# A change to a kernel

A Trainium2 kernel in Tile. Each change is traced through the code before it is run; then its result is given, and at the end why.

## The inputs

From the reference program:

~~~python
D_MODEL = 1024
BATCH = 1
SEQ = 512
DEPTH = 1
GRID_W = 64
CTX_LEN = 256
N_MIX_GROUPS = 4
D_GROUP = D_MODEL // N_MIX_GROUPS
D_MIX = N_MIX_GROUPS * D_GROUP
A_HEADS = 4
A_QK = 32
A_V = D_GROUP // A_HEADS
Q_BLOCK = 128
ROPE_BASE = 10000.0
B_HEADS = 4
B_DIM = D_GROUP // B_HEADS
WIN_R = 8
WIN_C = 16
POOL_SIZES = (2, 4, 8, 16)
POOL_CH = D_GROUP // len(POOL_SIZES)
HY_CH = D_GROUP
HY_ORDER = 2
HY_SHORT = 3
HY_BANDS = 16
HY_EMB = 1 + 2 * HY_BANDS
HY_HIDDEN = 64
HY_SIN_FREQ = 1.0
HY_MIN_DECAY = math.log(1e-2) / 1.5
HY_MAX_DECAY = math.log(1e-2) / 0.3
D_IN = 2 * A_HEADS * 2 * A_QK + A_HEADS * A_V + 3 * B_HEADS * B_DIM + D_GROUP + (HY_ORDER + 1) * HY_CH
N_EXPERTS = 16
N_EXPERT_GROUPS = 4
TOPK_GROUPS = 1
TOP_K = 2
D_EXPERT = 512
EPS = 1e-6
F32 = jnp.float32
ATTN_HEADS = 8
KV_HEADS = 2
Q_PER_KV = ATTN_HEADS // KV_HEADS
HEAD_DIM = 64
D_ATTN = ATTN_HEADS * HEAD_DIM
D_KV = KV_HEADS * HEAD_DIM
WINDOW = 128
BLOCK = 128
NUM_BUCKETS = 32
D_SSM = 512
def setup_inputs(seed=0):
    out = dict(first_inputs(seed))
    for name, value in second_inputs(seed + 1).items():
        if name != "x":
            out[name + "_2"] = value
    return out
def setup_inputs(seed=0):
    import zlib
    import numpy as np
    out = dict(_drawn_inputs(seed))
    spreads = {}
    factors = {'a_lambda': 8.0,
     'b_rpb': 8.0,
     'norm_gain_2': 8.0,
     'b_gate_2': 8.0,
     'attn_sink_2': 8.0,
     'rel_bias_table_2': 3.624,
     'ssm_a_re_2': 64.0,
     'ssm_a_im_2': 47.6,
     'ssm_log_dt_2': 49.744,
     'ssm_b_re_2': 64.0,
     'ssm_b_im_2': 64.0,
     'ssm_c_re_2': 64.0,
     'ssm_c_im_2': 64.0,
     'b_glu_2': 39.57}
    for name, (base, spread) in spreads.items():
        noise = np.random.default_rng([zlib.crc32(name.encode()), seed]).standard_normal(out[name].shape)
        drawn = base * np.exp(spread * noise) if base else spread * noise
        out[name] = jnp.asarray(drawn.astype(out[name].dtype))
    for name, factor in factors.items():
        out[name] = (out[name] * factor).astype(out[name].dtype)
    return out
~~~

## The kernel

This version passes the check below. Parts that the changes do not touch are left out, as marked.

~~~python
import math
from contextlib import ExitStack
import concourse.bass as bass
import concourse.tile as tile
from concourse import mybir
from concourse._compat import with_exitstack
F32 = mybir.dt.float32
F32R = mybir.dt.float32r
BF16 = mybir.dt.bfloat16
I32 = mybir.dt.int32
AF = mybir.ActivationFunctionType
ALU = mybir.AluOpType
AX = mybir.AxisListType
PSUM = bass.MemoryType.PSUM
DRAM = bass.MemoryType.DRAM
P = 128
S = 512
# ... lines 18 to 37 left out
def _host(i):
# ... lines 39 to 47 left out
    a["vec"] = np.concatenate(vec, axis=1)
# ... lines 49 to 59 left out
    a["hy_b"] = np.stack([f("hy_f_b1")[0], f("hy_f_b2")[0]], axis=1)
# ... lines 61 to 72 left out
    a["w_in_2"] = np.concatenate([w[:, 1280 + sp], w[:, 512:768], w[:, hp], w[:, 768 + hp], w[:, 1792 + sp],
                                  w[:, 2304:]], axis=1)
# ... lines 75 to 82 left out
def _split(x):
    import numpy as np
    x = np.asarray(x, np.float32)
    hi = (x.view(np.uint32) & np.uint32(0xFFFFF000)).view(np.float32)
    return hi, x - hi
def _consts():
# ... lines 89 to 100 left out
    ang = np.concatenate([(t // 64)[:, None] * inv, (t % 64)[:, None] * inv], axis=1)
# ... lines 102 to 127 left out
    lo, hi = math.log(1e-2) / 1.5, math.log(1e-2) / 0.3
    deltas = np.abs(np.linspace(lo, hi, 256))
# ... lines 130 to 134 left out
    for g, wd in enumerate((2, 4, 8, 16)):
# ... lines 136 to 147 left out
    a["wmask"] = np.tile(np.where(inw, 0.0, -1e30)[:, ::-1].astype(f4), (2, 1))
# ... lines 149 to 203 left out
def tile_model(ctx: ExitStack, tc: tile.TileContext, A, out):
    nc = tc.nc
    V, SC, G, SY, TE = nc.vector, nc.scalar, nc.gpsimd, nc.sync, nc.tensor
    root = ctx.enter_context(tc.tile_pool(name="root", bufs=1, reuse_waits="tile"))
    strm = ctx.enter_context(tc.tile_pool(name="strm", bufs=NRAW, reuse_waits="tile"))
    dram = ctx.enter_context(tc.tile_pool(name="dram", bufs=1, space=DRAM))
# ... lines 210 to 221 left out
        (eng or V).tensor_tensor(o, a, b, op=ALU.subtract)
    def add(o, a, b, eng=None):
        return (eng or V).tensor_tensor(o, a, b, op=ALU.add)
    def mul(o, a, b, eng=None):
        (eng or V).tensor_tensor(o, a, b, op=ALU.mult)
    def split(src, hi, lo):
        SC.copy(hi, src)
        sub(lo, src, hi.bitcast(F32))
    def mm3(ps, lh, ll, rh, rl, start, stop):
        TE.matmul(ps, lh, rh, start=start, stop=False)
        TE.matmul(ps, lh, rl, start=False, stop=False)
        TE.matmul(ps, ll, rh, start=False, stop=stop)
# ... lines 234 to 236 left out
    def wpair(src, view):
        hi = wpool[-1].tile([P, 1024], F32R, tag="wh", name=nm("wh"))
        lo = wpool[-1].tile([P, 1024], F32R, tag="wl", name=nm("wl"))
        split(src, view(hi), view(lo))
        return view(hi), view(lo)
    def load_w(src, raw=None):
# ... lines 243 to 246 left out
        for h in range(2):
            hi, lo = wpair(raw[:, 1024 * h:1024 * h + 1024], lambda t: t)
            ws += [(hi[:, :512], lo[:, :512]), (hi[:, 512:], lo[:, 512:])]
        return ws
    def bf_stack(pool, src, rows, cols):
        st = pool.tile([P, cols], F32, name=nm("stk"))
# ... lines 253 to 285 left out
    big = ctx.enter_context(tc.tile_pool(name="big", bufs=1, reuse_waits="tile"))
# ... lines 287 to 292 left out
    def nm(s="t"):
        bn[0] += 1
        return f"{s}{bn[0]}"
    ph1 = ExitStack()
    hh = [slot(F32R, "p (k t) -> p k t", k=4) for _ in range(2)]
    hl = [slot(F32R, "p (k t) -> p k t", k=4) for _ in range(2)]
# ... lines 299 to 304 left out
    def ada_mm(kc, ps, raw, row=None, alone=False):
# ... lines 306 to 309 left out
    def ada_end(b, ps, bias, pt=None):
        G.memset(bias, 0.0)
        for j in range(4):
            c = b * 2048 + 512 * j
            SY.dma_start(bias[32 * j:32 * j + 2], A["ada_b"][0:1, c:c + 512].partition_broadcast(2).rearrange("p o f -> p (o f)"))
        add(bias, bias, ps[:, :512])
        if b:
            for j in range(4):
                SY.dma_start(modd[b - 1][j:j + 1], bias[32 * j:32 * j + 1])
            return
        for i in range(4):
            TE.transpose(pt[:, P * i:P * i + P], bias[:, P * i:P * i + P], ident)
        v = pt[:, :512].rearrange("p (i a h r) -> p a h i r", i=4, a=2, h=2)
# ... lines 323 to 328 left out
    def chain(*gens):
        for g in gens:
            yield from g
    def take(gen, n=1):
        for _ in range(n):
            next(gen, None)
    def drain(gen):
        for _ in gen:
            pass
# ... lines 338 to 350 left out
    def nyq_mm(ps, altc, vh, vl, alone):
        for n, (tt, v) in enumerate(((0, vh), (0, vl), (1, vh), (1, vl))):
# ... lines 353 to 356 left out
    wp1 = ExitStack()
    wpool.append(wp1.enter_context(tc.tile_pool(name="wp1", bufs=3, side="right", reuse_waits="tile")))
    with tc.tile_pool(name="pz", bufs=8, space=PSUM, reuse_waits="tile") as pz, \
            tc.tile_pool(name="fl", bufs=1, side="right", reuse_waits="tile") as fl, \
            tc.tile_pool(name="nrm", bufs=1, reuse_waits="tile") as nrm:
# ... lines 362 to 377 left out
        def ada_load(kc):
            araw.append(tbl_tile(0, F32).rearrange("p a b -> p (a b)") if kc % 3 == 2 else raw_tile())
# ... lines 380 to 403 left out
        for layer, w in ((0, fw1), (1, fw2)):
# ... lines 405 to 407 left out
            SC.activation(f, ps[0:64], AF.Identity, bias=fb[:, layer:layer + 1])
# ... lines 409 to 428 left out
        for i in range(6):
            jk = hl[i % 2][:, 0:2].rearrange("p k t -> p (k t)")
            SC.activation(jk, toks[i], AF.Square, accum_out=rs[:, i:i + 1])
        V.tensor_scalar(rs, rs, 1.0 / D, EPS, op0=ALU.mult, op1=ALU.add)
        SC.activation(rs, rs, AF.Sqrt)
        V.reciprocal(rs, rs)
# ... lines 435 to 437 left out
        sqs = [fl.tile([P, 2, 256], F32, name=nm("sqs")) for _ in range(2)]
# ... lines 439 to 450 left out
        def norm_gen():
# ... lines 452 to 456 left out
            for k in range(KC):
                for src, n, hi, lo, ab in ((xs, 4, hh[k // 4][:, k % 4], hl[k // 4][:, k % 4], AB1),
                                           (cx, 2, hch[:, k], hcl[:, k], AB1c)):
                    pt = bank0()
                    for i in range(n):
                        TE.transpose(pt[:, P * i:P * i + P], src[:, i, P * k:P * k + P], ident)
                    w = n * P
                    SC.activation(hi, pt[:, :w], AF.Identity, bias=ab[:, 1, k:k + 1], scale=ab[:, 0, k:k + 1])
                    f = fl.tile([P, 512], F32, tag="sinf" if n == 4 else "sink", name=nm("hf"))
                    V.scalar_tensor_tensor(f[:, :w], pt[:, :w], ab[:, 0, k:k + 1], hi.bitcast(F32),
                                           op0=ALU.mult, op1=ALU.subtract)
                    if n == 4:
                        V.tensor_scalar(lo, f[:, :w], ab[:, 1, k:k + 1], None, op0=ALU.add)
                    else:
                        SC.activation(lo, f[:, :w], AF.Identity, bias=ab[:, 1, k:k + 1])
                yield
        side = norm_gen()
        def rel_rows():
# ... lines 475 to 478 left out
            G.memset(rel[96:97], -1e30)
# ... lines 480 to 487 left out
        def filt_norms():
# ... lines 489 to 493 left out
            SC.activation(hyn[:, 4], nps[:, :4], AF.Sqrt, bias=epst, scale=0.5)
            mul(hyn[:, 5], hyn[:, 4], vec[:, V_HS:V_HS + 4])
            V.reciprocal(hyn[:, 4], hyn[:, 4])
# ... lines 497 to 508 left out
        fold = [fl.tile([P, 2, 2, 256], F32, name=nm("fold")) for _ in range(2)]
        phs = []
        def fold_filter(part, o):
            hl_ = slot(F32R) if o else fl.tile([P, 2048], F32R, tag="ph", name=nm("ph"))
            ph, pl = hl_.rearrange("p (a s t c) -> a p s t c", a=2, s=2, t=2)
            g = fold[o]
            for tt in (1, 0):
                add(g[:, 0, tt], filt[:, tt, o, part], filt[:, tt + 2, o, part])
                sub(g[:, 1, tt], filt[:, tt, o, part], filt[:, tt + 2, o, part])
                split(g[:, :, tt], ph[:, :, tt], pl[:, :, tt])
            phs.append((ph, pl))
        def spectrum(n, part, o, f2):
            ph, pl = phs[n]
            c0 = o * 512 + part * 256
            ko = fl.tile([P, 2, 256], F32, tag="ko", name=nm("ko"), bufs=2)
            for j in range(2):
                if n or f2:
                    take(side)
                ps = bank0()[:, :256]
                dft_mm(ps, tbls[part], part, 2 * f2 + j, ph, pl, dfx)
                SC.copy(ko[:, j], ps)
            dst = kspec[2 * f2:2 * f2 + 2, :, c0:c0 + 256].rearrange("f p c -> p f c")
            if f2 == 0 and part == 0:
                V.tensor_scalar_mul(ko[0:1, 0], ko[0:1, 0], 0.5)
                ps = bank0()[0:2, :256]
                nyq_mm(ps, altc, ph, pl, True)
# ... lines 535 to 543 left out
        for n, (part, o) in enumerate(steps):
            for f2 in range(2):
                spectrum(n, part, o, f2)
                if f2 == 0 and n < 3:
                    fold_filter(*steps[n + 1])
            if n < 2:
                (filt_norms, rel_rows)[n]()
        for _ in side:
            pass
    hys = ExitStack()
    hyp = hys.enter_context(tc.tile_pool(name="hyp", bufs=1, reuse_waits="tile"))
    hyu = hyp.tile([P, 6, 514], F32, name="hyu")
    pool_u = hyp.tile([P, 2, 544], F32, name="pool_u")
    G.memset(pool_u, 0.0)
    G.memset(hyu, 0.0)
    bones = const("bones", [P, P])
# ... lines 560 to 573 stand in the diff
            hi = hs[k // 4][:, k % 4] if isinstance(hs, list) else hs[:, k]
            lo = ls[k // 4][:, k % 4] if isinstance(ls, list) else ls[:, k]
            mm3(ps[:, :n], wh[:, k], wl[:, k], hi, lo, k == 0, k == KC - 1)
    w_in = A["w_in"]
    def t512(s):
        return tmp.tile([P, S], F32, tag="t512", name=nm(s), bufs=2)
    def qk_proj(his, los, col_k, col_q, roped, qscale, bank):
        late = []
        def rotate(ps, hi, lo):
            xr = t512("rx")
            SC.copy(xr, ps)
            def rest():
                p2 = pacc()
                TE.matmul(p2, perm, xr, start=True, stop=True)
# ... lines 588 to 591 left out
                split(xr, hi, lo)
            late.append(rest)
        for col, c0, isk in ((col_k, 0, True), (col_q, 768, False)):
            w = fm_chunk(w_in, col)
            for m in range(2):
                hi, lo = his[m][:, c0:c0 + S], los[m][:, c0:c0 + S]
# ... lines 598 to 601 left out
                if roped:
                    rotate(ps, hi, lo)
                elif isk:
                    split(ps, hi, lo)
                else:
                    xr = t512("rx")
                    SC.mul(xr, ps, qscale)
                    split(xr, hi, lo)
                if isk:
                    pc = bank()
                    proj(w[m], hch, hcl, pc, C)
                    split(pc[:, :C], his[m][:, S:768], los[m][:, S:768])
                yield
        return late
    def qk_tile(pool=tmp):
        return pool.tile([P, 1280], F32R, tag="qk", name=nm("qk"), bufs=4)
    stacks = []
    def stack_heads(hi, lo):
        for r0 in range(0, P, 32):
            t = qk_tile(qap if len(stacks) > 3 else tmp)
            r = slice(r0, r0 + 32)
            G.dma_start(t[0:32], hi[r])
            for o, k, q in ((32, hi, lo), (64, lo, hi)):
                G.dma_start(t[o:o + 32, :768], k[r, :768])
# ... lines 626 to 649 stand in the diff
        def load():
            if len(raws) < len(todo):
                b, kc = todo[len(raws)]
                raws.append(slot(F32))
                SY.dma_start(raws[-1], A["ada_w"][kc * P:(kc + 1) * P, b * 2048:(b + 1) * 2048])
        load()
        load()
        acc = None
        for i, (b, kc) in enumerate(todo):
            yield
            ps = pacc()
            ada_mm(0, ps, raws[i], kc, True)
            if kc == 0:
# ... lines 663 to 668 left out
    def ada_bias(b):
        bias = qap.tile([P, S], F32, tag="ab", name=nm("ab"))
        G.memset(bias, 0.0)
        for j in range(4):
            c = b * 2048 + 512 * j
            SY.dma_start(bias[32 * j:32 * j + 1], A["ada_b"][0:1, c:c + 512])
        return bias
    vt = tmp.tile([P, 6, 512], F32, name="vt")
    rps = ExitStack()
    with rps:
        rpool = rps.enter_context(tc.tile_pool(name="rp", bufs=1, reuse_waits="tile"))
# ... lines 680 to 683 left out
        qa = [[rpool.tile([P, 1280], F32R, name=nm("qa")) for _ in range(2)] for _ in range(2)]
        def qk_a():
            last = yield from qk_proj(*qa, 256, 0, True, 1.0, phalf)
# ... lines 687 to 689 left out
        take(qka, 5)
        stack = chain(*(stack_heads(hi, lo) for hi, lo in zip(*qa)))
        def v_proj(col, c0):
# ... lines 693 to 695 left out
            for h in range(2):
                hi, lo = wpair(raw[:, 1024 * h:1024 * h + 1024], lambda t: t)
                vw += [(hi[:, 256 * k:256 * k + 256], lo[:, 256 * k:256 * k + 256]) for k in range(4)]
# ... lines 699 to 709 left out
        for i, _ in enumerate(v_proj(512, 0)):
            if i == 0:
                drain(qka)
            take(stack, 1)
        for _ in v_proj(1280, 256):
            take(stack, 1)
    def hy_proj():
        for ch in range(4):
            w = fm_chunk(w_in, 1536 + 256 * ch)
            for m in range(2):
                ps = pacc()
                proj(w[m], hh, hl, ps, S)
                if ch == 0:
                    SC.copy(pool_u[:, m, 16:528], ps)
                else:
                    SC.copy(hyu[:, 2 * (ch - 1) + m, 1:513], ps)
                yield
# ... lines 727 to 730 left out
    lam = root.tile([P, 4], F32, name="lam")
# ... lines 732 to 734 left out
    V.tensor_reduce(lam[:, 0:2], lp, axis=AX.X, op=ALU.add)
    SC.activation(lam[:, 0:2], lam[:, 0:2], AF.Exp)
    sub(lam[:, 2:3], lam[:, 1:2], lam[:, 0:1])
    V.tensor_scalar_add(lam[:, 3:4], lam[:, 2:3], -LAM_INIT)
    subg = root.tile([P, 1], F32, name="subg")
    V.tensor_scalar_mul(subg, vec[:, V_SUB:V_SUB + 1], 1.0 - LAM_INIT)
    scale_a = 32.0 ** -0.5
    def transpose_p(ap_, p):
        at = ap_.tile([P, 6, P], F32, tag="at", name=nm("at"), bufs=4)
        for a, n in ((0, 4), (4, 2)):
            pt = pacc()
            for k in range(n):
                TE.transpose(pt[:, k * P:k * P + P], p[:, (a + k) * P:(a + k) * P + P], ident)
            SC.copy(at[:, a:a + n].rearrange("p k q -> p (k q)"), pt[:, :n * P])
        return at
    def attn_out(pair, qt, ats, col0, o):
        po = pacc()
        for kt in range(6):
            for j in range(2):
                TE.matmul(po[64 * j:64 * j + 64, :P], vt[:, kt, col0 + (2 * pair + j) * 64:][:, :64],
                          ats[j][:, kt], start=(kt == 0), stop=(kt == 5))
        V.tensor_copy(o[:, qt * P:qt * P + P], po[:, :P])
    wmask = tmp.tile([P, 64], F32, name="wmask")
    SY.dma_start(wmask, A["wmask"])
    qb = []
    def qk_b():
        qb.extend([qk_tile() for _ in range(2)] for _ in range(2))
        yield from qk_proj(*qb, 1024, 768, False, 0.125, pacc)
    def norm_a(pair, o):
        sq = t512("sqA")
        mul(sq, o, o)
        p2 = pacc()
        TE.matmul(p2, bones, sq, start=True, stop=True)
        SC.activation(sq, p2, AF.Sqrt, bias=epst)
# ... lines 769 to 809 stand in the diff
                SY.dma_start(T2[t][64 * hf:64 * hf + 64, h, hf:15 + hf],
                             bass.AP(tensor=rpd.tensor, offset=rpd.offset + (2 * t + h) * 15 * P,
                                     ap=[[1, 64], [P, 15], [1, 64]]))
        for r, a, b in ((slice(0, P), 1, 15), (slice(0, 64), 0, 1), (slice(64, P), 15, 16)):
# ... lines 814 to 819 stand in the diff
        SY.dma_start(icnt, A["icnt"])
        wbd = plp.tile([P, 2, P], F32, name="wbd")
        G.memset(wbd, 0.0)
        for g in range(4):
            r = (g % 2) * 64
            SY.dma_start(wbd[r:r + 64, g // 2, r:r + 64], A["pool_w"][g])
        pw = plp.tile([P, 2, 544], F32, name="pw")
        for m in range(2):
            u = pool_u[:, m]
            a, b = pw[:, 0], pw[:, 1]
            add(a[:, 1:544], u[:, 0:543], u[:, 1:544], eng=G)
            lo = 0 if m else 64
            add(b[lo:P, 2:543], a[lo:P, 1:542], a[lo:P, 3:544], eng=G)
# ... lines 833 to 840 left out
            ps = pacc()
# ... lines 842 to 847 left out
    tbp = tbs.enter_context(tc.tile_pool(name="tbf", bufs=1, side="right", reuse_waits="tile"))
    tb = [tbp.tile([P, 2, 2, S], F32R, name=nm("tb")) for _ in range(2)]
    itb = [tbp.tile([P, 2, 4, 258], F32R, name=nm("itb")) for _ in range(2)]
# ... lines 851 to 862 left out
    def fold_split(vf, pt, m):
        for b in range(4):
            TE.transpose(pt[:, b * P:b * P + P], vf[:, b // 2, b % 2 * P:b % 2 * P + P], ident)
        cs = slice(m * P, m * P + P)
        split(pt.rearrange("p (s t c) -> p s t c", s=2, t=2), vth[:, :, :, cs], vtl[:, :, :, cs])
    def conv_gen():
        for i in (4, 5, 0, 1, 2, 3):
            d = x2[:, i - 2] if i in (2, 3) else plp.tile([P, S], F32, tag="cv", name=nm("cv"), bufs=2)
# ... lines 871 to 878 left out
                    V.scalar_tensor_tensor(o_, hyu[:, i, 2 + lo_:2 + hi_:st_], c[2], d[:, lo_:hi_:st_],
                                           op0=ALU.mult, op1=ALU.add)
            else:
                V.scalar_tensor_tensor(d, hyu[:, i, 2:514], c[2], d, op0=ALU.mult, op1=ALU.add)
            if i > 3:
                vf = plp.tile([P, 2, 256], F32, tag="cv", name=nm("vf"), bufs=2)
                for sg, op in ((0, ALU.add), (1, ALU.subtract)):
                    V.tensor_tensor(vf[:, sg, 1:], d[:, 1:256], d[:, 511:256:-1], op=op)
                    V.tensor_tensor(vf[:, sg, 0:1], d[:, 0:1], d[:, 256:257], op=op)
                fold_split(vf, pacc(), i - 4)
            yield
    mix_slot(1)
    def norm_gen(o):
# ... lines 892 to 927 stand in the diff
    mo = ExitStack()
    wpool.append(mo.enter_context(tc.tile_pool(name="wp2", bufs=4, reuse_waits="tile")))
    gg = slot(F32, "p (a d) -> p a d", a=2)
    g1b, g2b = gg[:, 0], gg[:, 1]
    mod_row(g1b, 2)
    mod_row(g2b, 5)
    pps = ExitStack()
    pph = pps.enter_context(tc.tile_pool(name="pph", bufs=4, space=PSUM, reuse_waits="tile"))
    def pacc(tag="acc"):
        return pph.tile([P, 512], F32, tag=tag, name=nm("ps"))
    with tc.tile_pool(name="hy", bufs=1, reuse_waits="tile") as hy:
        yh = hy.tile([P, 4, 512], F32R, name="yh")
        yl = hy.tile([P, 4, 512], F32R, name="yl")
        for o in range(2):
            for fc in range(4):
                kt = hy.tile([P, 2, 256], F32, tag="kt", name=nm("kt"), bufs=2)
                SY.dma_start(kt, kspec[fc][:, o * 512:o * 512 + 512].rearrange("p (a c) -> p a c", a=2))
                ps = pacc("acc")
# ... lines 946 to 960 left out
            for m in range(2):
                sym, asy = pacc("acc")[:, :258], pacc("acc")[:, :256]
# ... lines 963 to 980 left out
                if o == 0:
# ... lines 982 to 985 left out
                    fold_split(zf, pacc("acc"), m)
# ... lines 987 to 991 left out
    tbs.close()
    h2d = dram.tile([S, D], F32, name="h2d")
    ml = mo.enter_context(tc.tile_pool(name="ml", bufs=1, reuse_waits="tile"))
# ... lines 995 to 1002 left out
    grow = [ml.tile([P, D], F32, name=nm("grow")) for _ in range(3)]
# ... lines 1004 to 1011 left out
    xrp = exs.enter_context(tc.tile_pool(name="xr", bufs=3, reuse_waits="tile"))
    rt = ExitStack()
    rp = rt.enter_context(tc.tile_pool(name="rt", bufs=1, reuse_waits="tile"))
    def r16(n, shape=(4, 16), dt=F32):
        return rp.tile([P, *shape], dt, name=nm(n))
    x1t = [slot(F32, "p (a d) -> p a d", a=2) for _ in range(2)]
# ... lines 1018 to 1026 left out
    V.scalar_tensor_tensor(A2b, A2b, 1.0, n2b, op0=ALU.add, op1=ALU.mult)
# ... lines 1028 to 1041 left out
    ps = pacc()
# ... lines 1043 to 1057 left out
    def out_end(ps, tt, ns):
# ... lines 1059 to 1061 left out
        SC.activation(ps, x1[tt][:, ns], AF.Square, accum_out=ss[:, n, tt:tt + 1])
    def flip(tt, n, xT, eng):
        ps = pacc()
# ... lines 1065 to 1083 left out
    def pair_mm(ps, lh, raws, first, last):
        for k in range(4):
            for i, raw in enumerate(raws):
                c = slice(64 * i, 64 * i + 64)
                TE.matmul(ps[c], lh[:, k, c], raw[:, k * 512:k * 512 + 512], start=first and k == 0, stop=last and k == 3)
    def wload(name, e, rows, cols, mk):
        raw = wraw(name, e, rows, cols, mk)
        ws = []
        for h in range(2):
            hi, lo = mk("wh"), mk("wl")
            split(raw[:, 1024 * h:1024 * h + 1024], hi, lo)
            ws += [(hi[:, :512], lo[:, :512]), (hi[:, 512:], lo[:, 512:])]
# ... lines 1096 to 1100 left out
        add(h, h, B2b, eng=G)
        G.dma_start(h2d[tt * P:(tt + 1) * P, :], h)
    n0, n1 = slice(0, 512), slice(512, 1024)
    pss = [pacc("w") for _ in range(4)]
    for half in range(2):
        w = w_out(half, n0)
        for tt in range(4):
            out_mm(pss[tt], w, half, tt)
    for tt in range(4):
        out_end(pss[tt], tt, n0)
    wh2 = [w_out(half, n1) for half in range(2)]
    pre = [[wraw("moe_w1", i, slice(0, 512), slice(0, 512), mk0) for i in range(2)]]
    lgn, lgT = pacc(), pacc()
    nl, ee, sco, sel = (r16(n) for n in ("nl", "ee", "sco", "sel"))
    nm_, sm = r16("nm", (4,)), r16("sm", (4,))
    for pair in range(2):
        pss = [pacc("w") for _ in range(2)]
        xTs = [rp.tile([P, KC, P], F32, tag="xT", name=nm("xT"), bufs=2) for _ in range(2)]
        for t in range(2):
            flip(2 * pair + t, 0, xTs[t], SC.copy)
        order = [(0, 0), (1, 0), (0, 1), (1, 1)] if pair == 0 else [(0, 0), (0, 1), (1, 0), (1, 1)]
        for t, half in order:
            tt = 2 * pair + t
            out_mm(pss[t], wh2[half], half, tt)
# ... lines 1125 to 1127 left out
            out_end(pss[t], tt, n1)
            add(r1[:, c], ss[:, 0, c], ss[:, 1, c])
            root2 = SC.activation(r1[:, c], r1[:, c], AF.Sqrt, scale=1.0 / D, bias=epst)
            V.reciprocal(r1[:, c], r1[:, c])
# ... lines 1132 to 1139 left out
            V.tensor_reduce(nm_[:, c], nl[:, tt], axis=AX.X, op=ALU.min)
# ... lines 1141 to 1145 left out
    ph1.close()
    iota = misc[:, 128:256]
    for tt in range(4):
        c = slice(tt, tt + 1)
        with tc.issue_after(root2.ins):
            hold_a = SC.activation(ee[:, tt], nl[:, tt], AF.Exp, scale=-1.0, bias=nm_[:, c], accum_out=sm[:, c])
        V.reciprocal(sm[:, c], sm[:, c])
        V.scalar_tensor_tensor(sel[:, tt], ee[:, tt], sm[:, c], rowsb[:, 0:16], op0=ALU.mult, op1=ALU.add)
    with tc.issue_after(hold_a.ins):
        SC.activation(h3, h3, AF.Identity, scale=r1[:, 3:4])
    add(h3, h3, B2b, eng=G)
# ... lines 1157 to 1164 left out
    V.reduce_max(gs.rearrange("p t g -> p (t g)"), pb, axis=AX.X)
    gm, g1h = r16("gm", (4,)), r16("g1h", (4, 4))
    b4 = lambda t: t.unsqueeze(2).to_broadcast([P, 4, 4])
    V.reduce_max(gm, gs, axis=AX.X)
    V.tensor_tensor(g1h, gs, b4(gm), op=ALU.is_ge)
    mul(g1h, g1h, misc[:, 16:20].unsqueeze(1).to_broadcast([P, 4, 4]))
    V.reduce_max(gm, g1h, axis=AX.X)
    V.tensor_tensor(g1h, g1h, b4(gm), op=ALU.is_equal)
    bt4 = [P, 16, 4, 4]
    Ar = rp.tile([P, 16, 4, 4], F32, tag="sq", name="Ar")
    V.tensor_tensor(Ar, s4.unsqueeze(2).to_broadcast(bt4), s4.unsqueeze(3).to_broadcast(bt4), op=ALU.is_ge)
    mul(Ar, Ar, misc[:, 100:116].rearrange("p (a b) -> p a b", a=4).unsqueeze(1).to_broadcast(bt4))
    ra, rb = r16("ra", (16, 4)), r16("rb", (16, 4))
    V.reduce_sum(ra, Ar, axis=AX.X)
    V.reduce_sum(rb, Ar.rearrange("p t a b -> p t b a"), axis=AX.X)
# ... lines 1180 to 1190 left out
    pos = pacc()
# ... lines 1192 to 1197 left out
    def pick(row, out=None, n="pk", dt=F32):
        pr = r16("pr", (2, 4, 16))
        mul(pr, M, row)
        o = r16(n, (8,), dt)
        V.reduce_sum(o.rearrange("p (t k) -> p k t", k=2), pr, axis=AX.X)
# ... lines 1203 to 1210 left out
    V.tensor_tensor(Ls0, im.unsqueeze(1).unsqueeze(1).to_broadcast(b64), v0.unsqueeze(3).to_broadcast(b64), op=ALU.is_equal)
    sps_ = pacc()
# ... lines 1213 to 1222 left out
    V.tensor_tensor(cmp, key.unsqueeze(1).to_broadcast(b16), key.unsqueeze(2).to_broadcast(b16), op=ALU.is_gt)
    V.reduce_sum(rr[:, 0], cmp, axis=AX.X)
    V.tensor_scalar_add(rr[:, 1], rr[:, 0], 1.0)
    hu, ht = r16("hu", (2, 16)), r16("ht", (2, 16))
    V.scalar_tensor_tensor(ht, rr, 2.5, rr, op0=ALU.is_gt, op1=ALU.mult)
    add(ht, ht, rr)
    V.scalar_tensor_tensor(hu, rr, 8.0, ht, op0=ALU.add, op1=ALU.min)
# ... lines 1230 to 1233 left out
    V.tensor_single_scalar(ex, key, 0.5, op=ALU.is_gt)
    for lim in (128.5, 256.5, 384.5):
        V.scalar_tensor_tensor(ex, key, lim, ex, op0=ALU.is_gt, op1=ALU.add)
# ... lines 1237 to 1242 left out
    V.tensor_tensor(over, p4, b416(cap), op=ALU.is_ge)
# ... lines 1244 to 1254 left out
    row = lambda t, n: t[:, :n].unsqueeze(1).to_broadcast([P, 8, n])
# ... lines 1256 to 1263 left out
    tps = pacc()
# ... lines 1265 to 1269 left out
    with tc.issue_after(hold_v.ins):
        for tt in range(4):
            SC.activation(sco[:, tt], ee[:, tt], AF.Identity, scale=sm[:, tt:tt + 1])
# ... lines 1273 to 1275 left out
        V.reciprocal(ws, ws)
# ... lines 1277 to 1295 left out
        V.reduce_sum(ef[:, 0:NOV], eo, axis=AX.X)
        V.tensor_scalar_min(ef[:, 0:NOV], ef[:, 0:NOV], 15.0)
        V.tensor_copy(ef[:, NOV:NOV + 1], cum[0:1, 15:16])
        V.reduce_sum(ef[:, NOV + 1:], er, axis=AX.X)
        V.tensor_copy(ovr, ef)
    rt.close()
    pps.close()
    pq = mo.enter_context(tc.tile_pool(name="pq", bufs=8, space=PSUM, reuse_waits="tile"))
    def bank():
        return pq.tile([P, 512], F32, tag="b", name=nm("pb"))
    ex_ = exs.enter_context(tc.tile_pool(name="ex", bufs=2, reuse_waits="tile"))
# ... lines 1307 to 1322 left out
    def expert_ops(cols, e, held=None):
        two = isinstance(e, tuple)
        def mk(tag):
# ... lines 1326 to 1330 left out
            if len(have[0]) < n:
                have[0].append(make())
# ... lines 1333 to 1337 left out
        for gc in cols:
            g = grow[grown[0] % 3]
            grown[0] += 1
            G.indirect_dma_start(g[:], None, h2d[:], bass.IndirectOffsetOnAxis(ap=tT[:, gc:gc + 1] if gc else tS, axis=0),
                                 bounds_check=S - 1, oob_is_err=False)
            rows.append(g)
        yield
        gs = []
        for g in rows:
# ... lines 1347 to 1356 left out
            gs.append((gh, gl))
        yield
        hps = [[mk("bank"), mk("bank")] for _ in ts]
# ... lines 1360 to 1374 left out
        for t in ts:
# ... lines 1376 to 1378 left out
            hss.append(hs)
        yield
        tps = []
        for t in ts:
# ... lines 1383 to 1390 left out
            tps.append((th, tl))
        yield
        ys = [(mk("yh"), mk("yl")) for _ in ts]
# ... lines 1394 to 1408 left out
        for t in ts:
            ohs.append(mk("oh"))
            V.tensor_scalar(ohs[t], i512, tf[:, cols[t]:cols[t] + 1], None, op0=ALU.is_equal)
        for n in range(2):
            ns = slice(n * 512, n * 512 + 512)
            for tt in range(4):
                ps = mk("bank")
                for t in ts:
                    for i, y in enumerate(ys[t]):
# ... lines 1418 to 1429 left out
    for o in "LDSDSDSSSD":
        plan.append(large if o == "L" else (single if o == "S" else double).pop(0))
# ... lines 1432 to 1435 left out
    next(gens[0])
    next(gens[0])
    for e in range(NG):
        more = e + 1 < NG
        if more:
            next(gens[e + 1])
        if more and e and e != MID:
            next(gens[e + 1])
        if not more:
            drain(gens[e - 2])
            next(gens[e - 1])
            next(gens[e - 1])
        if e == 0:
            with tc.issue_after(hold_a.ins), tc.issue_after(hold_v.ins):
                next(gens[0])
# ... lines 1451 to 1453 left out
            V.reduce_sum(gsl_, gps[:, :3 * NTL].rearrange("p (c n) -> p n c", c=3), axis=AX.X)
            next(gens[1])
        else:
            next(gens[e])
        if e > 1:
            drain(gens[e - 2] if more else gens[e - 1])
        if e and more:
            next(gens[e - 1])
        next(gens[e])
        if e == MID:
            next(gens[e + 1])
        if e and more:
            next(gens[e - 1])
    drain(gens[NG - 1])
    rest = nc.values_load(ovr[0:1, NOV:NOV + 1], min_val=0, max_val=NOV)
    with tc.If(rest > 0):
        held = {}
        for j in range(NOV):
            drain(expert_ops([NU + j], expert_id(j), held))
    exs.close()
    fg2 = slot(F32)[:, :D]
    mul(fg2, fgb, fgb, eng=G)
    b2 = ctx.enter_context(tc.tile_pool(name="b2", bufs=1, side="right", reuse_waits="tile"))
    wp3 = ctx.enter_context(tc.tile_pool(name="wp3", bufs=3, side="right", reuse_waits="tile"))
    x1d = dram.tile([4, P, D], F32, name="x1d")
    with tc.tile_pool(name="n2", bufs=1, reuse_waits="tile") as n2:
        s1, rc = (n2.tile([P, 4], F32, name=nm("s")) for _ in range(2))
        s1h, s2h = (n2.tile([P, 2, 4], F32, name=nm("s")) for _ in range(2))
        SC.activation(rc[:, 0:1], epst, AF.Sqrt)
        hps = [bank() for _ in range(8)]
        for tt in range(4):
            c = slice(tt, tt + 1)
            for n in range(2):
                ns = slice(n * 512, n * 512 + 512)
                sq = n2.tile([P, 512], F32, tag="sq", name=nm("sq"), bufs=6)
                SC.activation(sq, x1[tt][:, ns], AF.Square, accum_out=s1h[:, n, c])
                V.tensor_tensor_reduce(sq, sq, fg2[:, ns], scale=1.0, scalar=0.0, op0=ALU.mult, op1=ALU.add,
                                       accum_out=s2h[:, n, c])
# ... lines 1492 to 1495 left out
            V.reciprocal(rc[:, c], rc[:, c])
# ... lines 1497 to 1500 left out
        hth = [slot(F32R, "p (k t) -> p k t", k=4) for _ in range(2)]
        htl = [slot(F32R, "p (k t) -> p k t", k=4) for _ in range(2)]
        for k in range(KC):
            g = gg[:, k:k + 1]
            hi, lo = hth[k // 4][:, k % 4], htl[k // 4][:, k % 4]
# ... lines 1506 to 1534 left out
    pb = ctx.enter_context(tc.tile_pool(name="pb", bufs=6, space=PSUM, reuse_waits="tile"))
# ... lines 1536 to 1539 left out
    att = b2.tile([P, 4, S], F32, name="att2")
# ... lines 1541 to 1582 left out
    gq = gqs.enter_context(tc.tile_pool(name="gq", bufs=1, side="right", reuse_waits="tile"))
# ... lines 1584 to 1612 left out
    for ch in range(2):
        w = fm_chunk(w2, 768 + 256 * ch)
        for m in range(2):
# ... lines 1616 to 1620 left out
            qs = [q2s[i][:, 2 * ch + m] for i in range(2)]
# ... lines 1622 to 1625 left out
    sp0 = sp0s.enter_context(tc.tile_pool(name="sp0", bufs=1, reuse_waits="tile"))
    def tt_(o, a, b, op, eng=None):
        (eng or V).tensor_tensor(o, a, b, op=op)
    def frac(t, k):
        V.tensor_scalar(k, t, MAGIC, None, op0=ALU.add)
        V.tensor_scalar(k, k, MAGIC, None, op0=ALU.subtract)
# ... lines 1632 to 1634 left out
        SC.activation(s_out, t, AF.Sin, scale=6.283185)
        V.tensor_single_scalar(k, t, 0.25, op=ALU.is_gt)
        V.scalar_tensor_tensor(t, t, 0.25, k, op0=ALU.add, op1=ALU.subtract)
        SC.activation(c_out, t, AF.Sin, scale=6.283185)
# ... lines 1639 to 1645 left out
    with tc.tile_pool(name="spt", bufs=1, reuse_waits="tile") as spt:
        def st(n, shape, dt=F32, **kw):
# ... lines 1648 to 1668 left out
        V.tensor_scalar(r8, rho, 8.0, None, op0=ALU.mult)
        frac(r8, k_)
        SC.activation(a8, x_, AF.Exp, scale=8.0)
# ... lines 1672 to 1674 left out
        SC.activation(e1, e1, AF.Tanh, scale=0.5)
# ... lines 1676 to 1684 left out
        V.tensor_scalar(e1, e1, 2.0, None, op0=ALU.mult)
# ... lines 1686 to 1688 left out
        V.tensor_single_scalar(mf, mf, 1.0, op=ALU.is_lt)
# ... lines 1690 to 1696 left out
        V.tensor_scalar(t_, rho, 0.5, None, op0=ALU.mult)
        frac(t_, k_)
        SC.activation(hs_, t_, AF.Sin, scale=6.283185)
# ... lines 1700 to 1732 left out
    def gq_scores(n, hp):
# ... lines 1734 to 1739 left out
        for a in range(2):
            pss = [bank2(), bank2()]
# ... lines 1742 to 1746 left out
            for kv in range(2):
                V.tensor_tensor_reduce(W[:, kv, a, :nk], pss[kv][:, :nk], T5[:, kv * 4 + h4, ::-1][:, off:off + nk],
                                       scale=1.0, scalar=-1e30, op0=ALU.add, op1=ALU.max,
                                       accum_out=sm[:, 0, 2 * kv + a:2 * kv + a + 1])
# ... lines 1751 to 1755 left out
        for kv in range(2):
            for a in range(2):
                i = 2 * kv + a
                SC.activation(W[:, kv, a, :nk], W[:, kv, a, :nk], AF.Exp, bias=sm[:, 0, i:i + 1],
                              accum_out=sm[:, 2, i:i + 1])
# ... lines 1761 to 1802 left out
    ssm_in(0, G, Gt, tts.enter_context(tc.tile_pool(name="tt0", bufs=1, reuse_waits="tile")).tile([P, 8, 8, 16], F32, name="Tt0"))
# ... lines 1804 to 1813 left out
    sp = sps.enter_context(tc.tile_pool(name="sp", bufs=1, reuse_waits="tile"))
    def st(n, shape, dt=F32, **kw):
# ... lines 1816 to 1840 left out
        for d, lo, n in ((0, 7, 8), (1, 0, 7)):
# ... lines 1842 to 1873 left out
    def ssm_scan(bps, tabs):
# ... lines 1875 to 1894 left out
        X = zi
# ... lines 1896 to 1952 left out
    for q in range(4):
# ... lines 1954 to 1959 left out
        X = ssm_scan(bps, tabs)
# ... lines 1961 to 1976 left out
    b3 = ctx.enter_context(tc.tile_pool(name="b3", bufs=1, reuse_waits="tile"))
    xr = b3.tile([P, 4, D], F32, name="xr")
    SY.dma_start(xr, x1d.rearrange("t p d -> p t d"))
    gl = ctx.enter_context(tc.tile_pool(name="gl", bufs=1, reuse_waits="tile"))
# ... lines 1981 to 1984 left out
    pss = [bank2() for _ in range(4)]
# ... lines 1986 to 1991 left out
        SC.activation(sg, pss[m], AF.Sigmoid, bias=vec[:, V_BGLU + m:V_BGLU + m + 1])
# ... lines 1993 to 1995 left out
        mul(s2_, s2_, zs[m], eng=G)
# ... lines 1997 to 2004 left out
    for n in range(2):
        ns = slice(n * 512, n * 512 + 512)
        pss = [bank2() for _ in range(4)]
# ... lines 2008 to 2047 left out
~~~

## The check

Each version is built for the chip and then run in the instruction-level simulator with its race detector on. The run must end, and the outputs must be finite and agree with the reference within bounds. A version can fail by a data race, a semaphore race, a deadlock, NaN or inf, wrong values, a read of memory that it has not written, or a refusal by the build. The simulator fills memory that was never written with NaN and refuses most reads of bytes that still belong to an earlier tile. Tile gives a tile its slot at its first write; tiles of one tag take their slots in the order in which the code first writes them, while other ready work may be reordered; a deadlock over slots is found when the kernel is built.

## Change 1, to the kernel above

~~~diff
--- before.py
+++ after.py
@@ -560,14 +560,16 @@
     tms = ExitStack()
     tmp = tms.enter_context(tc.tile_pool(name="tmp", bufs=1, reuse_waits="tile"))
     qas = ExitStack()
-    qap = qas.enter_context(tc.tile_pool(name="qa", bufs=1, reuse_waits="tile"))
+    qap = qas.enter_context(tc.tile_pool(name="qa", bufs=1, side="right", reuse_waits="tile"))
     pp = tms.enter_context(tc.tile_pool(name="pp", bufs=2, space=PSUM, reuse_waits="tile"))
     def pacc():
         return pp.tile([P, 512], F32, tag="o", name=nm("ps"))
-    def pwide():
-        return pp.tile([P, 1024], F32, tag="S", name=nm("psw"), bufs=3)
+    def ppair():
+        return pp.tile([P, 1536], F32, tag="S", name=nm("psw"))
+    halves = [0]
     def phalf():
-        return pwide()[:, :S]
+        halves[0] += 1
+        return ppair()[:, :S] if halves[0] % 2 else pacc()
     def proj(w, hs, ls, ps, n):
         wh, wl = w
         for k in range(KC):
@@ -626,24 +628,27 @@
                 G.dma_start(t[o:o + 32, 768:], q[r, 768:])
             stacks.append(t)
             yield
+    HALVES = (((0, 512), (512, 768)), ((0, 256), (256, 768)))
     def scores_a(pair, j, qt):
-        pss = [pwide(), pwide()]
+        pt = ppair()
         for c in range(2):
             t = stacks[4 * pair + 2 * j + c]
-            for a, b in ((0, 512), (512, 768)):
-                TE.matmul(pss[c][:, a:b], t[:96, 768 + qt * P:768 + qt * P + P], t[:96, a:b], start=True, stop=True)
-        return pss
+            for a, b in HALVES[c]:
+                TE.matmul(pt[:, 768 * c + a:768 * c + b], t[:96, 768 + qt * P:768 + qt * P + P], t[:96, a:b],
+                          start=True, stop=True)
+        return pt.rearrange("p (c k) -> p c k", c=2)
     def scores_b(his, los, pair, qt):
         hi, lo = his[pair], los[pair]
         qs = slice(768 + qt * P, 768 + qt * P + P)
-        pss = [pwide(), pwide()]
-        for a, b in ((0, 512), (512, 768)):
+        pt = ppair()
+        for h in range(2):
             for n in range(3):
                 for i in range(2):
                     r = slice(64 * i, 64 * i + 64)
-                    TE.matmul(pss[i][:, a:b], (lo if n == 2 else hi)[r, qs], (lo if n == 1 else hi)[r, a:b],
-                              start=(n == 0), stop=(n == 2))
-        return pss
+                    a, b = HALVES[i][h ^ i]
+                    TE.matmul(pt[:, 768 * i + a:768 * i + b], (lo if n == 2 else hi)[r, qs],
+                              (lo if n == 1 else hi)[r, a:b], start=(n == 0), stop=(n == 2))
+        return pt.rearrange("p (c k) -> p c k", c=2)
     def ada_gen():
         todo = [(b, kc) for b in (1, 2) for kc in range(KC)]
         raws = []
@@ -769,41 +774,48 @@
         V.reciprocal(sq, sq)
         V.scalar_tensor_tensor(o, o, subg, sq, op0=ALU.mult, op1=ALU.mult)
         split(o, mixh[0][:, pair], mixl[0][:, pair])
-    side = chain(hy_proj(), qk_b())
+    hyg = hy_proj()
+    side = chain((next(hyg) for _ in range(5)), qk_b(), hyg)
     ada = ada_gen()
     mix_slot(0)
-    with tc.tile_pool(name="att", bufs=2, reuse_waits="tile") as ap_:
-        for pair in range(2):
-            o = tmp.tile([P, S], F32, tag="oA", name=nm("oA"), bufs=2)
-            for qt in range(4):
-                ats = []
-                for j in range(2):
-                    st = ap_.tile([P, 8], F32, tag="st", name=nm("stA"), bufs=4)
-                    pss = scores_a(pair, j, qt)
-                    pr = ap_.tile([P, 2, 768], F32, tag="p", name=nm("pA"))
-                    for c in range(2):
-                        V.reduce_max(st[:, c:c + 1], pss[c][:, :768], axis=AX.X)
-                        V.tensor_scalar_mul(st[:, 2 + c:3 + c], st[:, c:c + 1], -scale_a)
-                        SC.activation(pr[:, c], pss[c][:, :768], AF.Exp, bias=st[:, 2 + c:3 + c],
-                                      scale=scale_a, accum_out=st[:, 4 + c:5 + c])
-                    V.reciprocal(st[:, 6:8], st[:, 4:6])
-                    mul(st[:, 7:8], st[:, 7:8], lam[:, 3:4])
-                    V.tensor_scalar_mul(pr[:, 1], pr[:, 1], st[:, 7:8])
-                    V.scalar_tensor_tensor(pr[:, 0], pr[:, 0], st[:, 6:7], pr[:, 1], op0=ALU.mult, op1=ALU.add)
-                    ats.append(transpose_p(ap_, pr[:, 0]))
-                    take(side, 1)
-                    take(ada, 1)
-                attn_out(pair, qt, ats, 0, o)
-            if pair == 0:
-                norm_a(0, o)
-    for _ in side:
-        pass
-    for _ in ada:
-        pass
-    wp1.close()
+    ap_ = tms.enter_context(tc.tile_pool(name="att", bufs=2, reuse_waits="tile"))
+    def soft_a(pss):
+        st = ap_.tile([P, 16], F32, tag="st", name=nm("stA"), bufs=4)
+        pr = ap_.tile([P, 2, 768], F32, tag="p", name=nm("pA"))
+        V.reduce_max(st[:, 0:2], pss, axis=AX.X)
+        V.tensor_scalar_mul(st[:, 2:4], st[:, 0:2], -scale_a)
+        for c in range(2):
+            SC.activation(pr[:, c], pss[:, c], AF.Exp, bias=st[:, 2 + c:3 + c],
+                          scale=scale_a, accum_out=st[:, 4 + c:5 + c])
+        V.reciprocal(st[:, 6:8], st[:, 4:6])
+        mul(st[:, 7:8], st[:, 7:8], lam[:, 3:4])
+        V.tensor_scalar_mul(pr[:, 1], pr[:, 1], st[:, 7:8])
+        V.scalar_tensor_tensor(pr[:, 0], pr[:, 0], st[:, 6:7], pr[:, 1], op0=ALU.mult, op1=ALU.add)
+        return pr[:, 0]
+    units_a = [(pair, qt, j) for pair in range(2) for qt in range(4) for j in range(2)]
+    units_b = [(pair, qt) for pair in range(2) for qt in range(4)]
+    pss = scores_a(0, 0, 0)
+    oA, ats = [], []
+    for n, (pair, qt, j) in enumerate(units_a):
+        pr = soft_a(pss)
+        if n == 0:
+            oA = [tmp.tile([P, S], F32, tag="oA", name=nm("oA"), bufs=2) for _ in range(2)]
+            take(side, 1)
+        pss = scores_a(*(units_a[n + 1][i] for i in (0, 2, 1))) if n < 15 else scores_b(*qb, *units_b[0])
+        take(side, n in (0, 2, 4, 6, 7, 9, 11, 13, 14))
+        take(ada, 1 if n < 13 else 0)
+        if n in (4, 8, 12):
+            take(ada, 1)
+        ats.append(transpose_p(ap_, pr))
+        if j:
+            attn_out(pair, qt, ats, 0, oA[pair])
+            ats = []
+        if n == 9:
+            norm_a(0, oA[0])
+    drain(ada)
+    o = oA[1]
     qas.close()
     T2 = [slot(F32, "p (h d k) -> p h d k", h=2, d=16) for _ in range(2)]
-    plp = tms.enter_context(tc.tile_pool(name="pl", bufs=1, reuse_waits="tile"))
     for t in range(2):
         for h in range(2):
             for hf in range(2):
@@ -814,6 +826,9 @@
             for h in range(2):
                 d = T2[t][r, h, a:b]
                 add(d, d, wmask[r].unsqueeze(1).to_broadcast([r.stop - r.start, b - a, 64]), eng=G)
+    drain(side)
+    wp1.close()
+    plp = tms.enter_context(tc.tile_pool(name="pl", bufs=1, reuse_waits="tile"))
     def pool_gen():
         mix_slot(2)
         icnt = plp.tile([P, 2, S], F32, name="icnt")
@@ -892,36 +907,40 @@
         norm_a(1, o)
         yield
     side = chain(pool_gen(), norm_gen(o), conv_gen())
-    with tc.tile_pool(name="att", bufs=2, reuse_waits="tile") as ap_:
-        for pair in range(2):
+    def soft_b(pss, pair, qt):
+        st = ap_.tile([P, 16], F32, tag="st", name=nm("stB"), bufs=4)
+        pc = ap_.tile([P, 2, 768], F32, tag="p", name=nm("pB"))
+        v3 = lambda t: t.rearrange("p (d k) -> p d k", k=64)
+        for j in range(2):
+            V.tensor_tensor_reduce(v3(pc[:, j, :S]), v3(pss[:, j, :S]),
+                                   T2[pair][:, j, 7 - 2 * qt:15 - 2 * qt, ::-1], scale=1.0, scalar=-1e30,
+                                   op0=ALU.add, op1=ALU.max, accum_out=st[:, j:j + 1])
+        V.reduce_max(st[:, 2:4], pss[:, :, S:], axis=AX.X)
+        for j in range(2):
+            V.tensor_scalar(st[:, 4 + j:5 + j], st[:, j:j + 1], st[:, 2 + j:3 + j], -1.0,
+                            op0=ALU.max, op1=ALU.mult)
+            SC.activation(pc[:, j, S:], pss[:, j, S:], AF.Exp, bias=st[:, 4 + j:5 + j],
+                          accum_out=st[:, 8 + j:9 + j])
+            SC.activation(pc[:, j, :S], pc[:, j, :S], AF.Exp, bias=st[:, 4 + j:5 + j],
+                          accum_out=st[:, 6 + j:7 + j])
+        add(st[:, 6:8], st[:, 6:8], st[:, 8:10])
+        V.reciprocal(st[:, 10:12], st[:, 6:8])
+        for j in range(2):
+            V.tensor_scalar_mul(pc[:, j], pc[:, j], st[:, 10 + j:11 + j])
+        return pc
+    for n, (pair, qt) in enumerate(units_b):
+        if qt == 0:
             o = t512("oB")
-            for qt in range(4):
-                ats = []
-                st = ap_.tile([P, 16], F32, tag="st", name=nm("stB"), bufs=4)
-                pss = scores_b(*qb, pair, qt)
-                pc = ap_.tile([P, 2, 768], F32, tag="p", name=nm("pB"))
-                v3 = lambda t: t.rearrange("p (d k) -> p d k", k=64)
-                for j in range(2):
-                    V.tensor_tensor_reduce(v3(pc[:, j, :S]), v3(pss[j][:, :S]),
-                                           T2[pair][:, j, 7 - 2 * qt:15 - 2 * qt, ::-1], scale=1.0, scalar=-1e30,
-                                           op0=ALU.add, op1=ALU.max, accum_out=st[:, j:j + 1])
-                    V.reduce_max(st[:, 2 + j:3 + j], pss[j][:, S:768], axis=AX.X)
-                    V.tensor_scalar(st[:, 4 + j:5 + j], st[:, j:j + 1], st[:, 2 + j:3 + j], -1.0,
-                                    op0=ALU.max, op1=ALU.mult)
-                    SC.activation(pc[:, j, S:], pss[j][:, S:768], AF.Exp, bias=st[:, 4 + j:5 + j],
-                                  accum_out=st[:, 8 + j:9 + j])
-                    SC.activation(pc[:, j, :S], pc[:, j, :S], AF.Exp, bias=st[:, 4 + j:5 + j],
-                                  accum_out=st[:, 6 + j:7 + j])
-                add(st[:, 6:8], st[:, 6:8], st[:, 8:10])
-                V.reciprocal(st[:, 10:12], st[:, 6:8])
-                for j in range(2):
-                    V.tensor_scalar_mul(pc[:, j], pc[:, j], st[:, 10 + j:11 + j])
-                    ats.append(transpose_p(ap_, pc[:, j]))
-                take(side, 1)
-                attn_out(pair, qt, ats, 256, o)
+        pc = soft_b(pss, pair, qt)
+        if n < 7:
+            pss = scores_b(*qb, *units_b[n + 1])
+        take(side, 1)
+        ats = [transpose_p(ap_, pc[:, j]) for j in range(2)]
+        take(side, 1)
+        attn_out(pair, qt, ats, 256, o)
+        if qt == 3:
             split(o, mixh[1][:, pair], mixl[1][:, pair])
-    for _ in side:
-        pass
+    drain(side)
     tms.close()
     hys.close()
     mix_slot(3)
~~~

### Trace

1. The diff, hunk by hunk.
- Hunk 1: `qap` moves to `side="right"`. `pwide` ([P,1024], tag "S", bufs=3) becomes `ppair` ([P,1536], tag "S", pool default bufs=2). `phalf` alternates between `ppair()[:, :S]` and `pacc()`.
- Hunk 2: `scores_a` and `scores_b` write both score blocks into one `ppair` tile at columns 768*c, split by `HALVES`.
- Hunk 3: attention A is pipelined. `side` becomes 5 `hy_proj` steps, `qk_b`, then the rest of `hyg`. Pool "att" is entered on `tms`, and `st` grows to [P,16]. `wp1.close()` and the creation of `plp` move down.
- Hunk 4: `drain(side)`, `wp1.close()` and `plp` come after the `T2` adds.
- Hunk 5: attention B is pipelined through `soft_b`, with two `take(side, 1)` per unit.

2. PSUM space. Tag "S" is 1536 × 4 B = 6 KiB = 3 banks, times 2 slots = 6 banks. Tag "o" is 1 bank times 2. The total is 8 of 8 banks, the same as 3×2 + 2 before.

3. Does any matmul cross a bank? Banks of `pt` are columns 0-511, 512-1023 and 1024-1535. In `scores_a`, c=0 writes 0:512 (bank 0) and 512:768 (bank 1). c=1 writes 768:1024 (bank 1) and 1024:1536 (bank 2). Each output stays inside one bank. All have `start=True, stop=True`, so clearing the bits of bank 1 twice leaves the data intact. All use `t[:96]` from partition 0, the same rows of the array.

4. Accumulation groups in `scores_b`. `HALVES[i][h ^ i]` gives:
- h=0, i=0: (0,512), columns 0:512, bank 0.
- h=0, i=1: `HALVES[1][1]` = (256,768), columns 1024:1536, bank 2.
- h=1, i=0: `HALVES[0][1]` = (512,768), columns 512:768, bank 1.
- h=1, i=1: `HALVES[1][0]` = (0,256), columns 768:1024, bank 1.

At h=0 the two groups sit in different banks. At h=1 both sit in bank 1, on all 128 output partitions, and the loop `for n ... for i` interleaves them.

5. Written-bits at h=1, run by hand. The Trainium skill, "PSUM — Partial Sum Buffer", states that a start matmul clears the bits of the whole bank on the quadrants it writes, and that a matmul without start overwrites where the bit is clear.
- n=0, i=0, start: clears bank 1, writes hi·hi to 512:768, sets those bits.
- n=0, i=1, start: clears bank 1 again, including 512:768, and writes 768:1024.
- n=1, i=0, no start: bits on 512:768 are clear, so `hi[r, qs]` × `lo[r, a:b]` overwrites the hi·hi term.
- n=1 and n=2 for i=1 add correctly, and n=2 for i=0 adds lo·hi.

Head i=0 keeps only the two small cross terms in its 256 context-key scores. `soft_b` reads them in `V.reduce_max(st[:, 2:4], pss[:, :, S:])` and in the Exp into `pc[:, j, S:]`. The scores are finite and near zero. On a chip this is a certain value fault in all 8 units of B.

6. Row tiles at h=1. `r = slice(64 * i, 64 * i + 64)` puts i=0 on partitions 0-63 and i=1 on 64-127 of both operands, so K=64 and the two are different row tiles of the array. The same PSUM page states that different row tiles may not access one bank at the same time, that software has to synchronise them, and that two such TensorE writes into one bank × quadrant raised the collision error when measured. The Trainium skill, "TensorE: Matmul & The Clock Gate", states that matmuls in distinct row groups run concurrently, starting a few ns apart.

Is there anything between the i=0 and i=1 matmuls? They are consecutive TensorE instructions into disjoint columns of one tile, 512:768 and 768:1024. Tile gives two TensorE instructions on one bank queue order only, and names row tiles as the case where that is not enough. The old code had `pss = [pwide(), pwide()]`, one tile per row tile. The new code puts six back-to-back matmuls from alternating row tiles into bank 1 with no wait. The first conflict is at n=0, i=1 of h=1, before the overwrite of step 5.

7. Is `qb` ready when `scores_b(*qb, *units_b[0])` is traced at n=15? Takes of `side`: one extra at n=0, plus n in (0,2,4,6,7,9,11,13,14), 10 in all (`range(True)` is one trip). Takes 1-5 (n=0,0,2,4,6) are `hy_proj` steps. Takes 6-9 (n=7,9,11,13) are the four yields of `qk_proj`. Take 10 (n=14) ends `qk_b` and runs `hyg` step 6. `qb` is filled at n=7 and fully written by n=13. `drain(side)` runs steps 7 and 8, still before `wp1.close()`.

8. Slots of tag "qk" in `tmp`, bufs=4. `stack_heads` puts stacks 0-3 in `tmp` and 4-7 in `qap`. Stacks 0-3 serve pair 0, units 0-7. The scores for unit 7 (pair 0, qt 3, j 1) are traced at n=6, and units 5 and 6 read stacks 2-3 and 0-1 earlier. The first `qb` write is traced at n=7, after the last reader, so no cycle forms.

9. Slots of "S" and "o". At most two "S" tiles are live: unit n under `soft_a` and unit n+1 under its matmuls. The readers of unit n are traced before unit n+2 is written. Each `pacc()` tile in `transpose_p`, `attn_out` and `hy_proj` is read out before the next step. Lines 598-601 of `qk_proj`, which use the changed `phalf`, are left out.

10. `ada` takes: n=0..12 give 13, plus 3, 16 in all. The loop yields first, so 15 bodies run and `drain(ada)` runs the last, before `qas.close()`.

11. SBUF tags. "p" has 2 slots: `pr` of unit 15 and the first `pc` rotate in order. "at" has 4 slots and needs 2 per `attn_out`. `oA[0]` is complete at n=7 and `norm_a(0, ...)` follows at n=9. `o = t512("oB")` holds one of two "t512" slots while `norm_a(1, o)` takes the other for `sq`. The reduce over `pss` [P,2,768] along X gives [P,2] from a single PSUM input, all columns written.

12. Pool order and SBUF space. `qap` opens on the right after `wp1` and closes before it. On the left, `tmp`, `rp`, "att" and `plp` open in order, and `tms.close()` releases in reverse. "att" now lives together with `plp`, as the second "att" pool did. The SBUF total cannot be formed, since pool contents are left out.

13. Weighing. Both faults sit at h=1 of the first `scores_b` call, at n=15, and both occur on every schedule. The row-tile writes into bank 1 meet at the second matmul of h=1, during the run. The lost hi·hi term arises one matmul later. The bank conflict should be met first. A refusal at build time is a smaller possibility. A pass is very unlikely.

Verdict before the run: it fails with a data race (chance of passing: 3 in 100).

### Result

The version failed with a data race.

~~~text
PsumBankConflict: PSUM bank conflict (core 0): PE WRITE(psw363_2393) and the earlier PE WRITE(psw363_2393) both use PSUM bank 4, partitions 0-31, and nothing orders them: the earlier instruction is PE instruction #1262 and engine PE is only synchronized with PE instructions through #1233. PSUM collision: two Tensor Engine matmuls from different row tiles (stationary operands at SBUF partitions 0 and 64, tiling mode 64x128) write the same PSUM bank quadrant (partitions 0-127 and 0-127) without ordering. The PE array runs different row tiles of one tiling mode concurrently; on trn2 this is NRT error 1004 (PSUM_COLLISION) at 4 or more fp32 columns per matmul and silently wrong sums at 1-2 columns.
Prior Instruction I-2400 :  PE Matmult out=[dt.float32@psw363_2393_set+512:[[1536, 128], [1, 256]]] in=[dt.float32r@qk271_1837_set+512:[[1280, 64], [1, 256]], dt.float32r@qk271_1837_set+768:[[1280, 64], [1, 128]]] start_tensor_calc=True stop_tensor_calc=False tile_size=(64, 128) tile_position=(0, 0) 
Current Instruction I-2401 :  PE Matmult out=[dt.float32@psw363_2393_set+768:[[1536, 128], [1, 256]]] in=[dt.float32r@qk271_1837_set+81920:[[1280, 64], [1, 256]], dt.float32r@qk271_1837_set+82688:[[1280, 64], [1, 128]]] start_tensor_calc=True stop_tensor_calc=False tile_size=(64, 128) tile_position=(64, 0) 
~~~

## Trying a fix

Step 6 found it: I-2400, tile_position=(0, 0), and I-2401, tile_position=(64, 0), write columns 512 and 768 of psw363_2393, both in PSUM bank 4, unordered. A tile per head in `scores_b` separates the row tiles, and the interleaved groups of step 5 too.

~~~diff
--- before.py
+++ after.py
@@ -641,13 +641,12 @@
         hi, lo = his[pair], los[pair]
         qs = slice(768 + qt * P, 768 + qt * P + P)
-        pt = ppair()
-        for h in range(2):
+        pts = [ppair(), ppair()]
+        for a, b in HALVES[0]:
             for n in range(3):
                 for i in range(2):
                     r = slice(64 * i, 64 * i + 64)
-                    a, b = HALVES[i][h ^ i]
-                    TE.matmul(pt[:, 768 * i + a:768 * i + b], (lo if n == 2 else hi)[r, qs],
+                    TE.matmul(pts[i][:, a:b], (lo if n == 2 else hi)[r, qs],
                               (lo if n == 1 else hi)[r, a:b], start=(n == 0), stop=(n == 2))
-        return pt.rearrange("p (c k) -> p c k", c=2)
+        return pts
     def ada_gen():
         todo = [(b, kc) for b in (1, 2) for kc in range(KC)]
@@ -913,12 +912,12 @@
         v3 = lambda t: t.rearrange("p (d k) -> p d k", k=64)
         for j in range(2):
-            V.tensor_tensor_reduce(v3(pc[:, j, :S]), v3(pss[:, j, :S]),
+            V.tensor_tensor_reduce(v3(pc[:, j, :S]), v3(pss[j][:, :S]),
                                    T2[pair][:, j, 7 - 2 * qt:15 - 2 * qt, ::-1], scale=1.0, scalar=-1e30,
                                    op0=ALU.add, op1=ALU.max, accum_out=st[:, j:j + 1])
-        V.reduce_max(st[:, 2:4], pss[:, :, S:], axis=AX.X)
         for j in range(2):
+            V.reduce_max(st[:, 2 + j:3 + j], pss[j][:, S:768], axis=AX.X)
             V.tensor_scalar(st[:, 4 + j:5 + j], st[:, j:j + 1], st[:, 2 + j:3 + j], -1.0,
                             op0=ALU.max, op1=ALU.mult)
-            SC.activation(pc[:, j, S:], pss[:, j, S:], AF.Exp, bias=st[:, 4 + j:5 + j],
+            SC.activation(pc[:, j, S:], pss[j][:, S:768], AF.Exp, bias=st[:, 4 + j:5 + j],
                           accum_out=st[:, 8 + j:9 + j])
             SC.activation(pc[:, j, :S], pc[:, j, :S], AF.Exp, bias=st[:, 4 + j:5 + j],
~~~

Each head now fills banks of its own tile, and its two groups end one after the other. PSUM stays at 8 banks, but one B unit takes both "S" slots. Every reader of the previous unit is traced before the next `scores_b`, and those readers need only earlier TensorE work, so no slot cycle is expected. The main remaining risk is a fault elsewhere in the reordered attention that the collision hid. Chance of passing: 86 in 100.

The patched version passed the check.

The pass confirms that one `ppair` tile per head in `scores_b` leaves no reported conflict and correct values; the patched version was not run on a chip. It cures the fault. B gives up its shared pair tile and the joint context reduce. With both "S" slots in one unit, the next unit's scores must wait for `soft_b` to read the previous ones. The try said that those readers need only earlier TensorE work, but in `soft_b` they also need `T2`, which DMAs and GpSimd adds fill, and a free "p" slot. All of that is traced earlier as well, so its conclusion that no slot cycle forms stands. `scores_a` keeps its shared tile and needs no mending: its operands all start at partition 0.

## Why change 1 failed

The deciding rule stands in the message and in the Trainium skill, "PSUM — Partial Sum Buffer": different row tiles must not access one bank at once, and software has to synchronise them. That page reports the error measured from 4 fp32 columns per matmul; these have 256, so a chip would be harmed too (not run). Before the change, `pss = [pwide(), pwide()]` protected the same slice and loop order: each row tile had its own two-bank tile.

The trace in hindsight. The forecast was right, and step 6, on the columns of step 4, decided it. One detail of step 12 is wrong, without effect on the verdict: `rp` is closed at the end of `with rps:`, before "att" opens, and not by `tms.close()`. The build accepted the kernel, so the space and pool order of step 12 held. The overwrite of step 5 was never run by itself: the first run stopped one matmul earlier, and the patched `scores_b` no longer has two open groups in one bank. It follows from the written-bits rule. Step 9 on `phalf` and step 12 on the SBUF total met left-out lines and said so; the ready `qb` of step 7 also passes through those lines of `qk_proj`. The patched version keeps all three and passed.

To carry over. When several matmul outputs are packed into one PSUM tile, map each output's columns to 512-column banks and note the start partition of its operands. Matmuls from different row tiles of one tiling mode with nothing ordering them, or two interleaved groups that each start, must not land in the same bank and quadrant.
